# A change to a kernel

A Trainium2 kernel in raw Bass. Each change is traced through the code before it is run; then its result is given, and at the end why.

## The inputs

From the reference program:

~~~python
D_MODEL = 1024
BATCH = 1
SEQ = 1024
DEPTH = 1
DEC_BATCH = 8
DEC_SEQ = 4
PAST_LEN = 8192
PAGE_SIZE = 128
D_RG = D_MODEL
RG_BLOCKS = 8
RG_BLOCK_W = D_RG // RG_BLOCKS
RG_C = 8.0
CONV_W = 4
D_SSD = D_MODEL
SSD_HEAD_DIM = 64
SSD_HEADS = D_SSD // SSD_HEAD_DIM
SSD_GROUPS = 2
SSD_STATE = 128
SSD_CHUNK = 128
D_SSD_CONV = D_SSD + 2 * SSD_GROUPS * SSD_STATE
D_XA = D_MODEL
MEM_HEADS = 4
MEM_HEAD_DIM = D_XA // MEM_HEADS
N_MEM = 256
D_MIX = D_RG + D_SSD + D_XA
IN_SIZES = (D_RG, D_RG, D_SSD_CONV, D_SSD, SSD_HEADS, D_XA, D_XA)
D_IN = sum(IN_SIZES)
DEEPNORM_ALPHA = (2 * DEPTH) ** 0.25
DEEPNORM_BETA = (8 * DEPTH) ** -0.25
LN_EPS = 1e-5
RMS_EPS = 1e-5
kernel_name = 'hymba_style_rglru_ssd_memxattn_step'
~~~

The reference program's inputs, by name, type and shape:

~~~text
x_prompt: float32 [1, 1024, 1024]
x_sample: float32 [8, 4, 1024]
mem_prompt: float32 [1, 256, 1024]
state_rg_conv: float32 [1, 8, 3, 1024]
state_rg_h: float32 [1, 8, 1024]
state_ssd_conv: float32 [1, 8, 3, 1536]
state_ssd_h: float32 [1, 8, 16, 64, 128]
cache_mem_k: float32 [1, 8, 256, 4, 256]
cache_mem_v: float32 [1, 8, 256, 4, 256]
w_in: float32 [1, 1024, 6672]
rg_conv_w: float32 [1, 4, 1024]
rg_conv_b: float32 [1, 1024]
w_rg_a: float32 [1, 8, 128, 128]
b_rg_a: float32 [1, 1024]
w_rg_i: float32 [1, 8, 128, 128]
b_rg_i: float32 [1, 1024]
rg_lambda: float32 [1, 1024]
ssd_conv_w: float32 [1, 4, 1536]
ssd_conv_b: float32 [1, 1536]
ssd_dt_bias: float32 [1, 16]
ssd_a_log: float32 [1, 16]
ssd_d: float32 [1, 16]
ssd_norm_g: float32 [1, 1024]
w_mem_k: float32 [1, 1024, 1024]
w_mem_v: float32 [1, 1024, 1024]
w_out: float32 [1, 3072, 1024]
ln_g: float32 [1, 1024]
ln_b: float32 [1, 1024]
~~~

## The kernel

This version passes the check below. Parts that the changes do not touch are left out, as marked.

~~~python
from contextlib import ExitStack
import concourse.bass as bass
from concourse import mybir
import numpy as np
F32 = mybir.dt.float32
F32R = mybir.dt.float32r
ALU = mybir.AluOpType
ACT = mybir.ActivationFunctionType
AX = mybir.AxisListType
P = 128
D = 1024
NT = D // P
SEQ, NB, DS = 1024, 8, 4
ST = NB * DS
T = SEQ + ST
CW = T // 3
LP = SEQ - 2 * CW
# ... lines 18 to 20 left out
XBC = 12
NG, HG, HD, NS = 2, 8, 64, 128
NH = NG * HG
Q = 128
NC = SEQ // Q
MH, MD, NM = 4, 256, 256
# ... lines 27 to 29 left out
UNIT = 1024
RAW, SLOTS = 3, 3
D_BCAST, D_TURN = 10, 13
STEPS = 2 * NC + NG
HALVES = 2 * NC
AHEAD = SLOTS - 1
PARTS = 4
U_RG = 0
U_ORG = U_RG + 2 * NT
U_XBC = U_ORG + 8
U_Z = U_XBC + XBC
U_OSSD = U_Z + 3 * NT
U_Q = U_OSSD + 8
U_XG = U_Q + NT
U_OXA = U_XG + NT
UNITS = U_OXA + 8
J_RG = 0
J_DT = J_RG + 2 * NT
J_XBC = J_DT + 1
J_Z = J_XBC + XBC
# ... lines 50 to 57 left out
IN_SHAPES = dict(
    xT=(P, NT, T), memT=(P, NT, NM), w_stream=(UNITS, P, UNIT), w_dt=(P, NT, NH),
    rg_par=(P, NT, 8), rg_state=(P, NT, NB * K1), rg_h0=(P, NT, NB), w_rg=(NT, P, 2, P),
# ... lines 61 to 66 stand in the diff
    h_sample=(NB, P, D), mem_kT=(P, NT, NM), mem_v=(P, 2, D),
)
class Steps:
    def __init__(self, eng, sem):
        self.eng, self.sem, self.n = eng, sem, 0
    def did(self, ins):
        ins.then_inc(self.sem, 1)
        self.n += 1
    def settle(self):
        self.eng.wait_ge(self.sem, self.n)
# ... lines 77 to 80 left out
def hybrid_step(nc, A, O):
    with ExitStack() as top:
        def sem(name):
            return top.enter_context(nc.semaphore(name))
        def sb(stack, name, shape, dt=F32):
            return stack.enter_context(nc.sbuf_tensor(name, shape, dt))
# ... lines 87 to 96 left out
        x_area = sb(top, "x_area", [P, 2 * NT * T])
        with ExitStack() as c:
# ... lines 99 to 111 stand in the diff
        s_acs = sb(cg, "s_acs", [P, T], F32R)
        s_tok = sb(cg, "s_tok", [P, NTT, 48])
        s_dec = sb(cg, "s_dec", [P, 16, NH])
        s_sel = sb(cg, "s_sel", [P, NH, HD], F32R)
        s_nsel = sb(cg, "s_nsel", [P, NH], F32R)
# ... lines 117 to 141 left out
        with ExitStack() as c:
            d_ts = sb(c, "d_ts", [48, T])
            d_da = sb(c, "d_da", [NH, T])
            d_acum = sb(c, "d_acum", [NH, T])
# ... lines 146 to 149 left out
            d_dg = d_lw[:, 0:16 * NH].rearrange("p (a b) -> p a b", b=NH)
            d_ones = d_lw[:, 16 * NH:16 * NH + P]
# ... lines 152 to 176 stand in the diff
        e_xd3 = whi[0:3 * ST, free, :].rearrange("p (g c) -> p g c", g=NG)
        e_bt3 = wlo[0:3 * ST, free, 0:NG * NS].rearrange("p (g n) -> p g n", g=NG)
        cg.close()
        with ExitStack() as cx:
            kT = sb(cx, "kT", [P, NT, NM])
            vm = sb(cx, "vm", [P, 2, D])
            m_raw = vm[:].rearrange("p a (k m) -> p (a k) m", m=NM)
            with ExitStack() as c:
                z_t = sb(c, "z_t", [P, T])
# ... lines 186 to 214 left out
        proj_ready = sem("proj_ready")
        proj_evac = sem("proj_evac")
        gate_tanh = sem("gate_tanh")
        gate_used = sem("gate_used")
# ... lines 219 to 238 left out
        dw_in, d_in = sem("dw_in"), sem("d_in")
        d_hi, d_lo = sem("d_hi"), sem("d_lo")
# ... lines 241 to 245 left out
        k_turned = sem("k_turned")
        k_seg, k_bcast = sem("k_seg"), sem("k_bcast")
# ... lines 248 to 253 stand in the diff
        e_hi, e_lo = sem("e_hi"), sem("e_lo")
        e_b, e_hm = sem("e_b"), sem("e_hm")
# ... lines 256 to 262 stand in the diff
        ln_var, ln_std, ln_norm, ln_y = sem("ln_var"), sem("ln_std"), sem("ln_norm"), sem("ln_y")
        m_in, m_hid, m_lod, kt_ready, kt_evac = sem("m_in"), sem("m_hid"), sem("m_lod"), sem("kt_ready"), sem("kt_evac")
        v_unit, v_evac = sem("v_unit"), sem("v_evac")
# ... lines 266 to 268 left out
        b_in = [sem("b_in0"), sem("b_in1")]
# ... lines 270 to 275 stand in the diff
                    return out_ready, 3 * NT * s + 3 * (n - first) + 3
            if n < U_ORG:
                return proj_ready, 3 * (J_RG + n - U_RG + 1)
# ... lines 279 to 288 stand in the diff
        lo_by_dve = (0, 1, U_OSSD)
# ... lines 290 to 325 left out
        def _(sp):
            loaded = [0]
            def load_units(upto):
                first, loaded[0] = loaded[0], max(loaded[0], upto)
                for n in range(first, upto):
                    if n >= RAW:
                        sp.wait_ge(*split_ready(n - RAW))
                    sp.dma_start(wraw[:, n % RAW, :], A["w_stream"][n]).then_inc(unit_landed[n % RAW], 16)
# ... lines 334 to 347 left out
            for i in range(NT):
                if i >= 2:
                    sp.wait_ge(rg_gates, 6 * (i - 1))
                sp.dma_start(r_w[:, i % 2, :], A["w_rg"][i].rearrange("p a c -> p (a c)")).then_inc(rw_in[i % 2], 16)
                load_units(2 * i + 2 + RAW)
            load_units(U_ORG + AHEAD)
            enter_after(sp, "R")
# ... lines 355 to 362 stand in the diff
            for n in range(U_Z + AHEAD - RAW, U_Z + AHEAD):
                sp.wait_ge(*split_ready(n))
            def load_state(b):
                sp.dma_start(e_h[:, b % 2, :], A["h0T"][b]).then_inc(hs_in[b % 2], 16)
            def store_state(b):
                sp.wait_ge(e_hd, NG * (b + 1))
                sp.dma_start(O["h_sample"][b], e_h[:, b % 2, :]).then_inc(hs_out[b % 2], 16)
# ... lines 370 to 390 left out
            def load_cache(n):
                if n >= 2:
                    sp.wait_ge(b_used, n - 1)
                src = A["cache_k"][n] if n < NB else A["cache_v"][n - NB]
# ... lines 395 to 411 left out
        def _(pool):
            def lo_units(a, b):
                for n in range(a, b):
                    if n in lo_by_dve:
                        continue
                    pool.wait_ge(hi_done, n + 1)
                    nc.gpsimd.tensor_tensor(lo_of(n), wraw[:, n % RAW, :], hi_of(n).bitcast(F32),
                                            ALU.subtract).then_inc(lo_done, 1)
# ... lines 420 to 426 left out
            gtt = nc.gpsimd.tensor_tensor
            def decayed_x(e):
                q, tt = step_shape(e)
# ... lines 430 to 440 left out
            def decay_prompt_state(e):
                g = e % 2
# ... lines 443 to 448 stand in the diff
            for e in range(STEPS):
                if e >= 2:
# ... lines 451 to 457 left out
                    pool.wait_ge(k_turned, e + 1)
# ... lines 459 to 475 stand in the diff
                    if ob > 1:
                        pool.wait_ge(ln_acc, (NT - 1) * i + ob - 1)
                    gtt(o_acc[:, i, 0:w], o_acc[:, i, 0:w] if ob > 1 else o_res[:, 0, c0:c0 + w], o_res[:, ob, c0:c0 + w],
                        ALU.add).then_inc(ln_acc, 1)
        @block.tensor
        def _(pe):
            mm = nc.tensor.matmul
# ... lines 483 to 508 left out
            def project_unit(j, n, bank_free, beside=lambda i: None):
                pe.wait_ge(*split_ready(n))
                project(j, whi[:, n % SLOTS, :], wlo[:, n % SLOTS, :], P, bank_free, beside)
            def project_all(j, n, tiles, freed, before, phase, first_free):
                for k in range(tiles):
                    if k == 1:
                        enter_after(pe, phase)
                    def bank_free(c):
# ... lines 517 to 637 left out
            def after_recurrence(ob, c):
                pe.wait_ge(*((proj_evac, 3 * NT + c + 1) if ob else (gate_used, 3 * (NT - 1) + c + 1)))
            out_project(0, U_ORG, 1, after_recurrence, ssd_prelude)
# ... lines 641 to 646 stand in the diff
                tk = slice(tt * P, tt * P + q)
                mask = s_maskr if e >= 2 else s_smaskr
                if e == 0:
                    pe.wait_ge(proj_evac, 3 * (NT + 1 + XBC))
# ... lines 651 to 658 stand in the diff
                for t in range(4):
                    nc.tensor.transpose(bank[0:q, 0, t * P:(t + 1) * P], mix[:, 4 * g + t, tk], ident[:])
# ... lines 661 to 665 left out
                mm(bank[0:q, 1, P:P + q], bc[:, g, tk], bc[:, 2 + g, tk], start=True, stop=True).then_inc(k_turned, 1)
                if e:
                    pe.wait_ge(k_exp, e)
                banks = 1 if q < Q else 2
                hn = HG // banks
# ... lines 671 to 676 stand in the diff
                    mm(o, s_acs[:, tk], s_nsel[:, h0:h0 + hn].unsqueeze(2).to_broadcast([P, hn, q]),
                       start=False, stop=False, skip_group_check=True)
# ... lines 679 to 693 left out
            def finish_step(e):
                q, tt = step_shape(e)
                g = e % 2
                if e:
                    pe.wait_ge(k_yd, e)
                if e >= 2:
                    pe.wait_ge(*((k_hd, e - 3) if e >= 4 else (k_zero, 1)))
                    for t in range(4):
                        mm(bank[:, 4, t * Q:(t + 1) * Q], k_h[:, (4 * g + t) * P:(4 * g + t + 1) * P],
                           bc[:, 2 + g, tt * P:tt * P + Q], start=True, stop=True)
                pe.wait_ge(k_m, e + 1)
# ... lines 705 to 715 stand in the diff
            for e in range(STEPS):
# ... lines 717 to 721 left out
            def memory_keys(t, n):
                if t >= 2:
                    pe.wait_ge(kt_evac, t - 1)
                for k in range(NT):
                    if t == 0 and k % 4 == 0:
                        pe.wait_ge(m_lod, k // 4 + 1)
                    last = split_product(bank[:, 6 + t % 2, 0:NM], whi[:, n % SLOTS, k * P:(k + 1) * P],
                                         wlo[:, n % SLOTS, k * P:(k + 1) * P], m_h[:, k, :], m_l[:, k, :],
                                         k == 0, k == NT - 1)
                last.then_inc(kt_ready, 1)
            def memory_values(half, j, n):
                if j == 0:
                    pe.wait_ge(*((v_evac, 1) if half else (kt_evac, NT)))
                for mt in range(2):
                    for k in (2 * j, 2 * j + 1):
                        wc = slice((k % 2) * 512, (k % 2) * 512 + 512)
                        last = split_product(bank[:, 6 + mt, :], m_h[:, k, mt * P:(mt + 1) * P],
                                             m_l[:, k, mt * P:(mt + 1) * P], whi[:, n % SLOTS, wc],
                                             wlo[:, n % SLOTS, wc], k == 0, k == NT - 1)
                last.then_inc(v_unit, 1)
            def square_sums(g, thirds=range(3)):
                pe.wait_ge(const_set, 1)
                pe.wait_ge(gate_used, 3 * NT + (12 if g == 0 else 21))
                for c in thirds:
# ... lines 746 to 774 stand in the diff
            leave_phase(pe)
            project_all(J_Q, U_Q, NT, proj_evac, 3 * (NT + 1 + XBC), "O1", lambda b: bank_added(1, b))
# ... lines 777 to 835 left out
            for k in range(NT):
                def bank_free(c):
# ... lines 838 to 861 left out
        def _(act):
# ... lines 863 to 865 left out
            def hi_units(upto):
                for n in range(his[0], min(upto, UNITS)):
                    act.wait_ge(unit_landed[n % RAW], 16 * (n // RAW + 1))
                    if n >= SLOTS:
                        act.wait_ge(*((proj_ready, 3 * (J_XG + NT)) if n >= U_OXA + SLOTS else unit_used(n - SLOTS)))
                    fn(hi_of(n), wraw[:, n % RAW, :], ACT.Copy).then_inc(hi_done, 1)
                his[0] = max(his[0], min(upto, UNITS))
# ... lines 873 to 884 left out
            def gate_thirds(j, dst):
                for c in range(3):
                    act.wait_ge(proj_ready, 3 * j + c + 1)
                    fn(dst[:, CW * c:CW * c + CW], bank[:, 3 * (j % 2) + c, 0:CW], ACT.Tanh, scale=0.5).then_inc(gate_tanh, 1)
# ... lines 889 to 931 left out
            for i in range(NT):
# ... lines 933 to 956 left out
                fn(r_xpad[:, cols], r_t[:, cols], ACT.Sqrt, scale=-0.25).then_inc(rg_root, 1)
            end_phase(act, "R")
            def ssd_prelude(q):
                if q == -1:
                    act.wait_ge(d_zero, 1)
                    act.wait_ge(dw_in, 96)
                    for c in range(3):
                        act.wait_ge(proj_ready, 3 * J_DT + c + 1)
# ... lines 965 to 971 stand in the diff
                    own.did(fn(s_nsel[:], d_c3[:], ACT.Copy, scale=-1.0))
# ... lines 973 to 975 left out
                if q == 2:
                    softplus_log(1, d_acum[:], d_lw[:])
# ... lines 978 to 983 stand in the diff
                if q == 8:
# ... lines 985 to 990 left out
            ssd_prelude(-1)
# ... lines 992 to 998 stand in the diff
                    evac_padded(J_XBC + k, c, c_xpad)
                hi_units(min(U_XBC + k + SLOTS + 1, U_Z + AHEAD))
                for i, cols in enumerate(conv_parts(k)):
# ... lines 1002 to 1004 left out
                    cols = slice(K1 + cols.start, K1 + cols.stop)
                    fn(c_t[:, cols], c_y[:, k % 2, cols], ACT.Tanh).then_inc(c_tanh, 1)
# ... lines 1007 to 1014 stand in the diff
                    fn(k_L[:, e % 2].rearrange("p (a h) i -> p a (h i)", a=2), bank[:, 2:4, :], ACT.Exp).then_inc(k_exp, 1)
                else:
# ... lines 1017 to 1025 stand in the diff
                    fn(e_bt3[0:ST, e, :], e_bt[:, e, :], ACT.Copy)
                    fn(e_bt3[ST:2 * ST, e, :], e_bt[:, e, :], ACT.Copy)
# ... lines 1028 to 1030 left out
                    fn(e_xd3[2 * ST:3 * ST, e, :], xd, ACT.Copy).then_inc(e_hi, 1)
# ... lines 1032 to 1034 left out
            def deviations(g, thirds=range(3)):
                for c in thirds:
                    act.wait_ge(z_sum, 3 * g + c + 1)
                    fn(z_ss[:, g, CW * c:CW * c + CW], bank[:, 3 * ((J_Z + 5 + 3 * g) % 2) + c, 0:CW], ACT.Sqrt,
                       scale=1.0 / (4 * P), bias=eps[:, 0:1]).then_inc(z_std, 1)
# ... lines 1040 to 1042 left out
            for k in range(NT):
                if k:
                    act.wait_ge(gate_mixed, NT + k)
                if k == 0:
                    act.wait_ge(m_in, 16)
                    for h in (0, 4):
                        fn(m_h[:, h:h + 4, :], m_raw[:, h:h + 4, :], ACT.Copy).then_inc(m_hid, 1)
                if k == NT - 1:
                    act.wait_ge(z_ssd, 5)
                    for c in range(3):
                        cols = slice(CW * c, CW * c + CW)
                        act.wait_ge(proj_ready, 3 * (J_Z + k) + c + 1)
# ... lines 1055 to 1064 stand in the diff
                    if k == 5:
                        act.wait_ge(z_ssd, 3)
# ... lines 1067 to 1077 stand in the diff
                    for n in range(3 * NT, 3 * NT + PARTS):
# ... lines 1079 to 1086 stand in the diff
                    last.then_inc(v_evac, 1)
            deviations(1, (2,))
# ... lines 1089 to 1160 left out
        def _(dve):
            own = Steps(dve, dve_step)
            tt_, ts_, stt = nc.vector.tensor_tensor, nc.vector.tensor_scalar, nc.vector.scalar_tensor_tensor
            copy = nc.vector.tensor_copy
# ... lines 1165 to 1190 left out
            def gate_thirds(j, n, buf, kept=None):
                for c in range(3):
                    dve.wait_ge(gate_tanh, 3 * n + c + 1)
                    cols = slice(CW * c, CW * c + CW)
                    if c == 2 and kept is not None:
                        own.did(stt(kept, buf[:, SEQ:T], 1.0, bank[:, 3 * (j % 2) + c, LP:CW], ALU.add, ALU.mult))
                        cols = slice(CW * c, SEQ)
                    stt(buf[:, cols], buf[:, cols], 1.0, bank[:, 3 * (j % 2) + c, 0:cols.stop - cols.start], ALU.add,
                        ALU.mult).then_inc(gate_used, 1)
                dve.wait_ge(gate_used, 3 * n + 3)
# ... lines 1201 to 1208 left out
            def out_steps(s, after_step=lambda q: None):
                n0 = 3 * NT * s
                for q in range(3 * NT):
# ... lines 1212 to 1214 left out
                    part = o_part[s][:, n % PARTS, :]
# ... lines 1216 to 1266 left out
            def ssd_prelude(q):
                r = "p (c i) -> p c i"
                if q == 0:
                    dve.wait_ge(proj_evac, 3 * NT + 3)
# ... lines 1271 to 1275 left out
                elif q == 4:
                    own.did(nc.vector.memset(d_ones, 1.0))
# ... lines 1278 to 1284 stand in the diff
                        nc.vector.tensor_tensor_scan(d_acum[:, k * P:k * P + m], keep, d_da[:, k * P:k * P + m], 0.0,
                                                     ALU.mult, ALU.add).then_inc(d_acum_ready, 1)
# ... lines 1287 to 1289 left out
                    copy(d_al[:, NC:16], sample(d_acum)[:, :, DS - 1]).then_inc(d_last, 1)
                elif q == 7:
                    dve.wait_ge(d_last, 1)
                    for cols, al, i in ((slice(0, SEQ), d_al[:, 0:NC], Q), (slice(SEQ, T), d_al[:, NC:16], DS)):
                        last = tt_(d_da[:, cols].rearrange(r, i=i), al.unsqueeze(2).to_broadcast([NH, 8, i]),
                                   d_acum[:, cols].rearrange(r, i=i), ALU.subtract)
                        if i == Q:
                            own.did(last)
# ... lines 1298 to 1304 stand in the diff
                        d_el[:].unsqueeze(2).to_broadcast([NH, 16, NH]), ALU.mult).then_inc(d_diag, 1)
                elif q == D_BCAST + 2:
                    dve.wait_ge(d_bcast, 1)
                    copy(s_dec[:].rearrange("p a b -> p (a b)"), bank[:, 7, 0:16 * NH]).then_inc(d_free, 1)
# ... lines 1309 to 1319 left out
            def finish_xbc(k, i=0):
# ... lines 1321 to 1323 left out
                part = conv_parts(k)[i]
# ... lines 1325 to 1350 left out
            def decays(e):
                q, tt = step_shape(e)
                g = e % 2
                dve.wait_ge(k_turned, e + 1)
# ... lines 1355 to 1357 left out
                if e >= 4:
# ... lines 1359 to 1373 stand in the diff
                    h = e_h[:, b % 2, 512 * g:512 * g + 512]
                    tt_(h, h, bank[:, 6, :], ALU.add).then_inc(e_hd, 1)
                dve.wait_ge(k_exp, e + 1)
                L = step_decays(e)
                tt_(L, L, bank[0:q, 1, P:P + q].unsqueeze(1).to_broadcast([q, HG, q]), ALU.mult).then_inc(k_m, 1)
            def finish_step(e):
                q, tt = step_shape(e)
                g = e % 2
                dve.wait_ge(k_y, e + 1)
# ... lines 1383 to 1399 stand in the diff
                    h = k_h[:, 512 * g:512 * g + 512]
                    tt_(h, h, bank[:, 6, :], ALU.add).then_inc(k_hd, 1)
            def split_sample_step(e):
                dve.wait_ge(e_hi, e + 1)
                own.did(tt_(e_bt3[2 * ST:3 * ST, e, :], e_bt[:, e, :], e_bt3[0:ST, e, :].bitcast(F32), ALU.subtract))
                tt_(e_xd3[ST:2 * ST, e, :], e_xd[:, e].rearrange("p h d -> p (h d)"), e_xd3[0:ST, e, :].bitcast(F32),
                    ALU.subtract).then_inc(e_lo, 1)
            for e in range(STEPS):
                decays(e)
                if e:
                    finish_step(e - 1)
# ... lines 1411 to 1416 stand in the diff
                    cols = slice(CW * c, CW * c + CW)
# ... lines 1418 to 1420 left out
            def add_last_squares(c):
                cols = slice(CW * c, CW * c + CW)
                dve.wait_ge(z_sqd, NT + c)
                tt_(z_ss[:, 1, cols], z_ss[:, 1, cols], z_sq[:, cols], ALU.add).then_inc(z_last, 1)
# ... lines 1425 to 1442 left out
            for k in range(NT):
                if k == 0:
                    dve.wait_ge(stored, 64)
                    for h in (0, 4):
                        dve.wait_ge(m_hid, h // 4 + 1)
                        tt_(m_l[:, h:h + 4, :], m_raw[:, h:h + 4, :], m_h[:, h:h + 4, :].bitcast(F32),
                            ALU.subtract).then_inc(m_lod, 1)
# ... lines 1450 to 1456 stand in the diff
                    for i in range(4):
# ... lines 1458 to 1571 left out
OFFSETS = dict(rg_x=0, rg_gate=D, xbc=2 * D, z=2 * D + XBC * P, dt=3 * D + XBC * P, q=3 * D + XBC * P + NH)
# ... lines 1573 to 1576 left out
def lay_out(i):
    w_in, w_out, w_k, w_v = i["w_in"][0], i["w_out"][0], i["w_mem_k"][0], i["w_mem_v"][0]
    def channel_unit(w, c):
        return w[:, c:c + P].reshape(NT, P, P).transpose(1, 0, 2).reshape(P, UNIT)
    def token_unit(w, half, j):
        return w[2 * P * j:2 * P * (j + 1), 512 * half:512 * half + 512].reshape(2, P, 512).transpose(1, 0, 2).reshape(P, UNIT)
    stream = []
    for t in range(NT):
        stream += [channel_unit(w_in, OFFSETS["rg_x"] + t * P), channel_unit(w_in, OFFSETS["rg_gate"] + t * P)]
# ... lines 1586 to 1593 stand in the diff
    stream += [channel_unit(w_out[2 * D:3 * D], t * P) for t in range(NT)]
# ... lines 1595 to 1604 left out
    return dict(
# ... lines 1606 to 1618 left out
        cache_v=i["cache_mem_v"][0].reshape(NB, 2, P, D).transpose(0, 2, 1, 3),
# ... lines 1620 to 1625 stand in the diff
    from concourse import bacc
# ... lines 1627 to 1629 left out
    A = {k: nc.dram_tensor(f"in_{k}", s, F32, kind="ExternalInput").ap() for k, s in IN_SHAPES.items()}
# ... lines 1631 to 1646 left out
~~~

## The check

Each version is built for the chip and then run in the instruction-level simulator with its race detector on. The run must end, and the outputs must be finite and agree with the reference within bounds. A version can fail by a data race, a semaphore race, a deadlock, NaN or inf, wrong values, a read of memory that it has not written, or a refusal by the build. The simulator fills memory that was never written with NaN and refuses most reads of bytes that still belong to an earlier tile. The race detector takes semaphore waits and drains, with what follows from them, as order. Queue order serves between TensorE's matmuls and transposes, except in the row-tile case below; on another engine it does not order a compute instruction's write after an earlier compute instruction's read, whatever the distance. It also counts as data races, when nothing orders them, two engines on one PSUM bank and 32-partition quadrant, reads included; two matmuls from different row tiles of one tiling mode into one bank and quadrant; and two Pool instructions in which different Q7 cores both read or both write the same 16 partitions, the cores being counted from each operand's start partition. A wait on an engine's compute instruction covers its earlier compute instructions. Most reads of SBUF or PSUM bytes last written under another tensor's name are refused, padding included.

## Change 1, to the kernel above

~~~diff
--- before.py
+++ after.py
@@ -61,6 +61,7 @@
     ssd_par=(P, XBC, 5), ssd_state=(P, XBC, NB * K1), head_par=(NH, 2), chan_par=(P, NT, 2),
     h0T=(NB, P, D), cache_k=(NB, P, NT, NM), cache_v=(NB, P, 2, D), ln=(P, NT, 2),
     c_ident=(P, P), c_mask=(P, P), c_smask=(ST, ST), c_sel=(P, NH), c_keep=(NH, Q + ST), c_batch=(3 * ST, NB),
+    c_chunk=(P, NC),
 )
 OUT_SHAPES = dict(
     y=(P, NT, T), rg_edge=(P, NT, 27), rg_last=(P, NT, 9), ssd_edge=(P, XBC, 27), h_prompt=(P, D),
@@ -99,13 +100,18 @@
             ml = sb(c, "ml", [P, NT, T], F32R)
         mix = sb(top, "mix", [P, NT, T])
         wraw = sb(top, "wraw", [P, RAW, UNIT])
+        with ExitStack() as c:
+            w_room = sb(c, "w_room", [P, SLOTS, UNIT])
         whi = sb(top, "whi", [P, SLOTS, UNIT], F32R)
         wlo = sb(top, "wlo", [P, SLOTS, UNIT], F32R)
         ident = sb(top, "ident", [P, P])
         identr = sb(top, "identr", [P, P], F32R)
         bank = top.enter_context(nc.psum_tensor("bank", [P, 8, 512], F32))
         scratch = nc.dram_tensor("partial", [P, NT, T], F32, kind="Internal").ap()
+        acum_rows = nc.dram_tensor("acum_rows", [2, NH, SEQ], F32, kind="Internal").ap()
         s_cp = sb(top, "s_cp", [P, NT, 2])
+        z_0s = sb(top, "z_0s", [P, ST])
+        z_0 = w_room[:, U_Z % SLOTS, :]
         ones = sb(top, "ones", [P, P])
         eps = sb(top, "eps", [P, 1])
         cg = top.enter_context(ExitStack())
@@ -152,25 +158,29 @@
             d_c1 = sb(c, "d_c1", [P, P])
             d_c2 = sb(c, "d_c2", [ST, ST])
             d_c3 = sb(c, "d_c3", [P, NH])
+            d_c4 = sb(c, "d_c4", [P, NC])
             o_part0 = sb(c, "o_part0", [P, PARTS, CW])
             o_mh0 = sb(c, "o_mh0", [P, NT, T], F32R)
         with ExitStack() as cs:
             bc = sb(cs, "bc", [P, 4, T])
+            k_n = sb(cs, "k_n", [P, NG, 2, 4 * Q], F32R)
             with ExitStack() as c:
                 c_t = sb(c, "c_t", [P, PADW + 1])
+                k_nr = sb(c, "k_nr", [P, NG, 2, 4 * Q])
                 c_edge = sb(c, "c_edge", [P, XBC, 27])
                 c_y = sb(c, "c_y", [P, 2, PADW + 1])
                 c_xpad = sb(c, "c_xpad", [P, PADW + 1])
             k_h = sb(cs, "k_h", [P, D])
             k_L = sb(cs, "k_L", [P, 2, HG, Q])
-            k_EA = sb(cs, "k_EA", [P, 4, Q])
+            k_EA = sb(cs, "k_EA", [P, 2, 4, Q])
+            k_sk = sb(cs, "k_sk", [P, 2, 4, Q])
             k_xs = sb(cs, "k_xs", [P, 2, HG, HD])
             k_xd = sb(cs, "k_xd", [P, 2, HG, HD])
             k_bt = sb(cs, "k_bt", [P, 2, Q])
             e_EA = sb(cs, "e_EA", [P, NG, 4, ST])
             e_bt = sb(cs, "e_bt", [ST, NG, NS])
             e_bm = sb(cs, "e_bm", [3 * ST, 2, NS], F32R)
-            e_y = sb(cs, "e_y", [P, 4, DS])
+            e_y = sb(cs, "e_y", [P, 2, 4, DS])
         e_h = wraw[:, 0:2, :]
         e_xd = wraw[0:ST, 2, :].rearrange("p (g h d) -> p g h d", g=NG, h=HG)
         free = (U_Z + AHEAD) % SLOTS
@@ -248,6 +258,9 @@
         k_y, k_st = sem("k_y"), sem("k_st")
         k_exp, k_ea = sem("k_exp"), sem("k_ea")
         k_zero = sem("k_zero")
+        d_low, rows_out, chunk_in, k_fill, k_rows = sem("d_low"), sem("rows_out"), sem("chunk_in"), sem("k_fill"), sem("k_rows")
+        k_btc, k_skip, k_out = sem("k_btc"), sem("k_skip"), sem("k_out")
+        e_yd, e_ya = sem("e_yd"), sem("e_ya")
         k_xt, k_m = sem("k_xt"), sem("k_m")
         k_yd, k_hd = sem("k_yd"), sem("k_hd")
         k_dec, k_hm = sem("k_dec"), sem("k_hm")
@@ -256,7 +269,7 @@
         e_st, e_hd = sem("e_st"), sem("e_hd")
         hs_in = [sem(f"hs_in{i}") for i in range(2)]
         hs_out = [sem(f"hs_out{i}") for i in range(2)]
-        z_sqd, z_ssd, z_last, z_gated = sem("z_sqd"), sem("z_ssd"), sem("z_last"), sem("z_gated")
+        z_sqd, z_ssd, z_last, z_gated, z0_evac = sem("z_sqd"), sem("z_ssd"), sem("z_last"), sem("z_gated"), sem("z0_evac")
         z_sum, z_std, z_g = sem("z_sum"), sem("z_std"), sem("z_g")
         ln_in, ln_acc, ln_mean = sem("ln_in"), sem("ln_acc"), sem("ln_mean")
         ln_off, ln_sqd, ln_sq = sem("ln_off"), sem("ln_sqd"), sem("ln_sq")
@@ -270,6 +283,10 @@
         b_q_ready, b_used, b_m, b_e, b_n, b_t, b_te = (sem("b_q_ready"), sem("b_used"), sem("b_m"), sem("b_e"),
                                                        sem("b_n"), sem("b_t"), sem("b_te"))
         b_out, b_ot = sem("b_out"), sem("b_ot")
+        def z_unit(k):
+            return U_Z if k == 0 else U_Z + 3 * k - 2
+        def memory_unit(i):
+            return U_Z + 3 * (i // 2) + 2 + i % 2 if i < 2 * NT - 2 else U_OSSD - 2 * NT + i
         def unit_used(n):
             for first, s in ((U_ORG, 0), (U_OSSD, 1), (U_OXA, 2)):
                 if first <= n < first + 8:
@@ -279,10 +296,11 @@
             if n < U_Z:
                 return proj_ready, 3 * (J_XBC + n - U_XBC + 1)
             if n < U_OSSD:
-                k, i = (n - U_Z) // 3, (n - U_Z) % 3
-                if i == 0:
-                    return proj_ready, 3 * (J_Z + k + 1)
-                return (kt_ready, 2 * k + i) if k < 4 else (v_unit, 2 * (k - 4) + i)
+                for k in range(NT):
+                    if n == z_unit(k):
+                        return proj_ready, 3 * (J_Z + k + 1)
+                i = [i for i in range(2 * NT) if memory_unit(i) == n][0]
+                return (kt_ready, i + 1) if i < NT else (v_unit, i - NT + 1)
             return proj_ready, 3 * (J_Q + n - U_Q + 1)
         phases = {name: i + 1 for i, name in enumerate(
             ("R", "O0", "C", "K", "O1", "X"))}
@@ -355,8 +373,23 @@
             sp.dma_start(O["rg_edge"], r_edge[:]).then_inc(stored, 16)
             sp.dma_start(O["rg_last"], r_last[:]).then_inc(stored, 16)
             for dst, src in ((d_keep[:], A["c_keep"]), (d_c1[:], A["c_mask"]), (d_c2[:], A["c_smask"]),
-                             (d_c3[:], A["c_sel"])):
+                             (d_c3[:], A["c_sel"]), (d_c4[:], A["c_chunk"])):
                 sp.dma_start(dst, src).then_inc(d_in, 16)
+            load_units(U_XBC + RAW)
+            sp.wait_ge(d_hi, 2)
+            sp.wait_ge(d_low, 1)
+            for part in range(2):
+                sp.dma_start(acum_rows[part], s_acs[32 * part:32 * part + NH, 0:SEQ].bitcast(F32)).then_inc(rows_out, 16)
+            load_units(U_XBC + RAW + 1)
+            sp.wait_ge(rows_out, 32)
+            sp.wait_ge(k_fill, 1)
+            for part in range(2):
+                for a in range(2):
+                    r = 64 + 2 * NC * part + NC * a
+                    for g in range(NG):
+                        rows = acum_rows[part, HG * g + a:HG * g + HG:2, :].rearrange("t (c i) -> c t i", i=Q)
+                        sp.dma_start(k_nr[r:r + NC, g, a, :].rearrange("c (t i) -> c t i", i=Q),
+                                     rows).then_inc(chunk_in, 16)
             load_units(U_Z + AHEAD)
             sp.wait_ge(c_edges, 1)
             sp.dma_start(O["ssd_edge"], c_edge[:]).then_inc(stored, 16)
@@ -443,6 +476,18 @@
                 pool.wait_ge(k_y, e + 1)
                 pool.wait_ge(*((k_hd, e - 3) if e >= 4 else (k_zero, 1)))
                 decay_state(k_h[:, 512 * g:512 * g + 512], (e - 2) // 2, g, k_hm)
+            def add_sample_y(e):
+                b, g = (e - 2) // 2, e % 2
+                pool.wait_ge(e_yd, e - 1)
+                if b == 0:
+                    pool.wait_ge(k_yd, g + 1)
+                y = mix[:, 4 * g:4 * g + 4, SEQ + DS * b:SEQ + DS * (b + 1)]
+                gtt(y, y, e_y[:, e % 2], ALU.add).then_inc(e_ya, 1)
+            def add_skip(e):
+                g, tt = e % 2, (e - 2) // 2
+                pool.wait_ge(k_skip, e - 1)
+                pool.wait_ge(k_yd, e + 1)
+                gtt(mix[:, 4 * g:4 * g + 4, tt * P:tt * P + Q], k_EA[:, e % 2], k_sk[:, e % 2], ALU.add).then_inc(k_out, 1)
             enter_after(pool, "C")
             nc.gpsimd.memset(k_h[:], 0.0).then_inc(k_zero, 1)
             pool.wait_ge(*split_ready(U_Z + AHEAD - 1))
@@ -459,17 +504,23 @@
                     pool.wait_ge(hs_in[b % 2], 16 * (b // 2 + 1))
                     decay_state(e_h[:, b % 2, 512 * g:512 * g + 512], NC + b, g, e_hm)
                 decayed_x(e)
+                if e >= 2:
+                    add_sample_y(e)
                 if e > 2:
                     decay_prompt_state(e - 1)
+                    add_skip(e - 1)
             decay_prompt_state(STEPS - 1)
+            add_skip(STEPS - 1)
             for k in range(NT):
-                lo_units(U_Z + AHEAD + 3 * k, U_Z + AHEAD + 3 * k + 3)
+                lo_units(U_Z + 3 * k + 1 if k else U_Z + AHEAD, U_Z + 3 * k + (2 if k else 4))
                 if k % 4 and k < NT - 1:
                     pool.wait_ge(z_sqd, k + 1)
                     if k % 4 > 1:
                         pool.wait_ge(z_ssd, k - 1 - k // 4)
                     nc.gpsimd.tensor_tensor(z_ss[:, k // 4, :], z_ss[:, k // 4, :], z_sq[:], ALU.add).then_inc(z_ssd, 1)
-            lo_units(U_OSSD + AHEAD, UNITS)
+                if k:
+                    lo_units(U_Z + 3 * k + 2, U_Z + 3 * k + 4)
+            lo_units(U_OSSD + 1, UNITS)
             for i, (c0, w) in enumerate(LN_COLS):
                 for ob in range(1, NT - (i == LN_LAST)):
                     pool.wait_ge(out_added, 6 * NT + NT * i + ob + 1)
@@ -641,6 +692,7 @@
             leave_phase(pe)
             project_all(J_XBC, U_XBC, XBC, proj_evac, 3 * (NT + 1), "O0", lambda b: bank_added(0, b))
             leave_phase(pe)
+            project_unit(J_Z, U_Z, lambda c: pe.wait_ge(proj_evac, 3 * (NT + 1) + 3 * (XBC - 2) + c + 1))
             def before_scan(e):
                 q, tt = step_shape(e)
                 g = e % 2
@@ -651,8 +703,13 @@
                     pe.wait_ge(c_out, XBC - 1)
                 else:
                     pe.wait_ge(k_m, e)
+                if e >= 3:
+                    pe.wait_ge(k_btc, e - 2)
                 if e == 1:
+                    pe.wait_ge(z0_evac, 3)
                     enter_after(pe, "C")
+                if e == 2:
+                    pe.wait_ge(k_rows, 1)
                 b = (e - 2) // 2
                 if e >= 2:
                     pe.wait_ge(hs_in[b % 2], 16 * (b // 2 + 1))
@@ -671,6 +728,11 @@
                 for b in range(banks):
                     h0 = HG * g + hn * b
                     o = bank[0:q, 2 + b, 0:hn * q]
+                    if e >= 2:
+                        mm(o, s_acs[:, tk], k_n[:, g, b, :], start=True, stop=False, skip_group_check=True)
+                        last = mm(o, identr[:], mask[:].unsqueeze(1).to_broadcast([q, hn, q]),
+                                  start=False, stop=True, skip_group_check=True)
+                        continue
                     for h in range(hn):
                         mm(bank[0:q, 2 + b, h * q:(h + 1) * q], s_sel[:, h0 + h, 0:1].to_broadcast([P, q]),
                            s_acs[:, tk], start=(h == 0), stop=False, skip_group_check=True)
@@ -705,11 +767,13 @@
                 decayed = step_decays(e)
                 for h in range(HG):
                     r = HD * (h % 2)
-                    last = mm(bank[r:r + HD, 5, (h // 2) * q:(h // 2 + 1) * q], k_xs[0:q, g, h, :], decayed[:, h, :],
+                    last = mm(bank[r:r + HD, 5, (h // 2) * q:(h // 2 + 1) * q], k_xs[0:q, g, h, :],
+                              decayed[:, h if e < 2 else 4 * (h % 2) + h // 2, :],
                               start=True, stop=True)
                 last.then_inc(k_y, 1)
                 if e >= 2:
                     pe.wait_ge(k_dec, e + 1)
+                    pe.wait_ge(k_btc, e - 1)
                     pe.wait_ge(*((e_hd, e) if e < STEPS - 1 else (k_hd, e - 2)))
                     mm(bank[:, 6, :], k_bt[:, g, :], k_xd[:, g].rearrange("p h d -> p (h d)"),
                        start=True, stop=True).then_inc(k_st, 1)
@@ -746,29 +810,33 @@
                     pe.wait_ge(*((z_last, c + 1) if g else (z_ssd, 3)))
                     mm(bank[:, 3 * ((J_Z + 5 + 3 * g) % 2) + c, 0:CW], ones[:], z_ss[:, g, CW * c:CW * c + CW],
                        start=True, stop=True).then_inc(z_sum, 1)
-            for k in range(NT):
+            for k in range(1, NT):
                 def bank_free(c):
-                    if k == 0:
-                        pe.wait_ge(*((k_yd, STEPS) if c else (k_exp, STEPS)))
-                    if k >= 2:
+                    if k == 1:
+                        pe.wait_ge(*((k_xt, STEPS), (k_m, STEPS), (k_exp, STEPS))[c])
+                        if c == 1:
+                            pe.wait_ge(k_btc, 2 * NC)
+                            pe.wait_ge(e_yd, 2 * NC)
+                    if k == 2 and c == 0:
+                        pe.wait_ge(k_yd, STEPS)
+                    if k > 2:
                         pe.wait_ge(gate_used, 3 * NT + 3 * (k - 2) + c + 1)
                     if k == 5:
                         pe.wait_ge(z_std, c + 1)
-                project_unit(J_Z + k, U_Z + 3 * k, bank_free)
-                if k == 0:
+                project_unit(J_Z + k, z_unit(k), bank_free)
+                if k == 1:
                     enter_after(pe, "K")
                 if k == 4:
                     square_sums(0)
-                for i in range(2):
-                    n = U_Z + 3 * k + 1 + i
+                for i in range(2 * k - 2, 2 * k if k < NT - 1 else 2 * NT):
+                    n = memory_unit(i)
                     pe.wait_ge(*split_ready(n))
-                    if k < 4:
-                        memory_keys(2 * k + i, n)
+                    if i < NT:
+                        memory_keys(i, n)
                     else:
-                        v = 2 * (k - 4) + i
-                        memory_values(v // 4, v % 4, n)
-                    if k == NT - 1:
-                        square_sums(1, (2,) if i else (0, 1))
+                        memory_values((i - NT) // 4, (i - NT) % 4, n)
+                    if k == NT - 1 and i < 2 * NT - 2:
+                        square_sums(1, (2,) if i % 2 else (0, 1))
             def after_gate(ob, c):
                 pe.wait_ge(*((gate_used, 6 * NT - 2 + c) if ob else (z_std, 3 + c + 1)))
             out_project(1, U_OSSD, 2, after_gate)
@@ -965,7 +1033,7 @@
                         fn(d_ts[0:NH, CW * c:CW * c + CW], bank[0:NH, 3 * (J_DT % 2) + c, 0:CW], ACT.Identity,
                            bias=d_hp[:, 0:1]).then_inc(proj_evac, 1)
                 if q == 0:
-                    act.wait_ge(d_in, 64)
+                    act.wait_ge(d_in, 80)
                     own.did(fn(s_maskr[:], d_c1[:], ACT.Copy))
                     own.did(fn(s_smaskr[:], d_c2[:], ACT.Copy))
                     own.did(fn(s_sel[:], d_c3[:].unsqueeze(2).to_broadcast([P, NH, HD]), ACT.Copy))
@@ -978,6 +1046,8 @@
                 if q == 7:
                     act.wait_ge(d_acum_ready, NC + 1)
                     act.wait_ge(const_set, 3)
+                    own.did(fn(s_acs[64:96, 0:SEQ].rearrange("p (c i) -> p c i", i=Q),
+                               d_c4[64:96, :].unsqueeze(2).to_broadcast([32, NC, Q]), ACT.Copy))
                     fn(s_acs[0:NH, :], d_acum[:], ACT.Copy).then_inc(d_hi, 1)
                     act.wait_ge(d_last, 1)
                     fn(d_el[:], d_al[:], ACT.Exp).then_inc(d_exp, 1)
@@ -992,7 +1062,16 @@
             hi_units(U_ORG + SLOTS)
             out_steps(0, U_ORG, U_Z + AHEAD, ssd_prelude)
             end_phase(act, "O0")
+            for g in range(NG):
+                for a in range(2):
+                    last = fn(k_n[:, g, a, :].rearrange("p (t i) -> p t i", i=Q),
+                              s_nsel[:, HG * g + a:HG * g + HG:2].bitcast(F32).unsqueeze(2).to_broadcast([P, 4, Q]), ACT.Copy)
+            fn(k_nr[64:96].rearrange("p g a c -> p (g a c)"),
+               s_nsel[64:96, 0:1].bitcast(F32).to_broadcast([32, 8 * NG * Q]), ACT.Copy).then_inc(k_fill, 1)
             for k in range(XBC):
+                if k == 3:
+                    act.wait_ge(chunk_in, 16 * 8)
+                    fn(k_n[64:96], k_nr[64:96], ACT.Copy).then_inc(k_rows, 1)
                 if k:
                     act.wait_ge(c_conv, k)
                 for c in range(3):
@@ -1007,8 +1086,27 @@
             end_phase(act, "C")
             for e in range(STEPS):
                 q, _ = step_shape(e)
+                g = e % 2
                 if e == 0:
+                    act.wait_ge(proj_ready, 3 * J_Z + 3)
+                    for c in range(3):
+                        src = bank[:, 3 * (J_Z % 2) + c, 0:CW]
+                        if c == 2:
+                            fn(z_0s[:], src[:, LP:CW], ACT.Copy)
+                            src = src[:, 0:LP]
+                        fn(z_0[:, CW * c:min(CW * c + CW, SEQ)], src, ACT.Copy).then_inc(z0_evac, 1)
                     act.wait_ge(stored, 48)
+                if e >= 2:
+                    if e >= 4:
+                        act.wait_ge(k_out, e - 3)
+                    for t in range(4):
+                        tk = slice(P * ((e - 2) // 2), P * ((e - 2) // 2) + P)
+                        last = fn(k_sk[:, g, t, :], mix[:, 4 * g + t, tk], ACT.Copy, scale=s_cp[:, 4 * g + t, 0:1])
+                    last.then_inc(k_skip, 1)
+                    act.wait_ge(k_turned, e + 1)
+                    if e >= 4:
+                        act.wait_ge(k_st, e - 3)
+                    fn(k_bt[:, g, :], bank[:, 1, 0:P], ACT.Copy).then_inc(k_btc, 1)
                 act.wait_ge(k_seg, e + 1)
                 if e >= 2:
                     act.wait_ge(k_y, e - 1)
@@ -1017,9 +1115,7 @@
                     fn(step_decays(e), bank[0:ST, 2, 0:HG * ST].rearrange("p (h i) -> p h i", h=HG),
                        ACT.Exp).then_inc(k_exp, 1)
                 act.wait_ge(k_bcast, e + 1)
-                if e >= 3:
-                    act.wait_ge(k_yd, e)
-                fn(k_EA[:] if e >= 2 else e_EA[:, e], bank[:, 7, 0:4 * q].rearrange("p (t i) -> p t i", t=4),
+                fn(k_EA[:, g] if e >= 2 else e_EA[:, e], bank[:, 7, 0:4 * q].rearrange("p (t i) -> p t i", t=4),
                    ACT.Exp).then_inc(k_ea, 1)
                 if e < 2:
                     act.wait_ge(k_m, e + 1)
@@ -1055,10 +1151,16 @@
                         fn(z_t[:, cols], bank[:, 3 * ((J_Z + k) % 2) + c, 0:CW], ACT.Tanh, scale=0.5).then_inc(gate_tanh, 1)
                         act.wait_ge(*((z_gated, c + 1) if c < 2 else (gate_mixed, 2 * NT)))
                         fn(z_sq[:, cols], mix[:, k, cols], ACT.Square).then_inc(z_sqd, 1)
-                    hi_units(U_OSSD + 1)
+                    hi_units(U_Z + 3 * k + 2)
                 else:
-                    gate_thirds(J_Z + k, z_t)
-                    hi_units(min(U_Z + 3 * k + SLOTS + 1, U_OSSD + AHEAD))
+                    if k:
+                        gate_thirds(J_Z + k, z_t)
+                    else:
+                        fn(z_t[:, 0:SEQ], z_0, ACT.Tanh, scale=0.5).then_inc(gate_tanh, 1)
+                        fn(z_t[:, SEQ:T], z_0s[:], ACT.Tanh, scale=0.5).then_inc(gate_tanh, 2)
+                        hi_units(U_Z + 3)
+                        act.wait_ge(gate_used, 3 * NT + 3)
+                    hi_units(U_Z + 3 * k + (2 if k else 4))
                     act.wait_ge(gate_mixed, NT + k + 1)
                     if k % 4 > 1:
                         act.wait_ge(z_ssd, k - 1 - k // 4)
@@ -1067,11 +1169,11 @@
                     fn(z_sq[:] if k % 4 else z_ss[:, k // 4, :], mix[:, k, :], ACT.Square).then_inc(z_sqd, 1)
                 if k == 4:
                     deviations(0)
-                for i in range(2):
-                    if k < 4:
-                        act.wait_ge(kt_ready, 2 * k + i + 1)
-                        fn(kT[:, 2 * k + i, :], bank[:, 6 + i, 0:NM], ACT.Copy).then_inc(kt_evac, 1)
-                    hi_units(min(U_Z + 3 * k + SLOTS + 2 + i, U_OSSD + AHEAD))
+                for i in range(2 if k else 0):
+                    if k <= 4:
+                        act.wait_ge(kt_ready, 2 * k - 2 + i + 1)
+                        fn(kT[:, 2 * k - 2 + i, :], bank[:, 6 + i, 0:NM], ACT.Copy).then_inc(kt_evac, 1)
+                    hi_units(U_Z + 3 * k + 3 + i)
                     if k in (5, 6):
                         scaled_hi(2 * (k - 5) + i)
                 if k == 4:
@@ -1079,8 +1181,10 @@
                         load_part(n)
                 if k == 7:
                     deviations(1, (0, 1))
-                if k in (5, 7):
-                    half = (k - 5) // 2
+                if k in (6, 7):
+                    half = k - 6
+                    if half:
+                        hi_units(U_OSSD + AHEAD)
                     act.wait_ge(v_unit, 4 * (half + 1))
                     for mt in range(2):
                         last = fn(vm[:, mt, 512 * half:512 * half + 512], bank[:, 6 + mt, :], ACT.Copy)
@@ -1278,7 +1382,7 @@
                     own.did(ts_(d_da[:], d_ts[0:NH, :], d_hp[:, 2:3], -1.0, ALU.mult, ALU.mult))
                     own.settle()
                 elif q == 6:
-                    dve.wait_ge(d_in, 64)
+                    dve.wait_ge(d_in, 80)
                     for k in range(NTT):
                         m = min(P, T - k * P)
                         keep = d_keep[:, 0:Q] if k < NC else d_keep[:, Q:Q + ST]
@@ -1298,7 +1402,7 @@
                     last.then_inc(d_rows, 1)
                     dve.wait_ge(d_hi, 2)
                     dve.wait_ge(const_set, 3)
-                    own.did(tt_(s_acs[32:48, :], d_acum[:], s_acs[0:NH, :].bitcast(F32), ALU.subtract))
+                    tt_(s_acs[32:48, :], d_acum[:], s_acs[0:NH, :].bitcast(F32), ALU.subtract).then_inc(d_low, 1)
                     dve.wait_ge(d_exp, 1)
                     dve.wait_ge(ident_in, 16)
                     tt_(d_dg, ident[0:NH, 0:NH].unsqueeze(1).to_broadcast([NH, 16, NH]),
@@ -1359,15 +1463,16 @@
                     dve.wait_ge(k_st, e - 3)
                 tt_(k_xs[0:q, g], bank[0:q, 0, :].rearrange("p (h d) -> p h d", h=HG),
                     s_tok[0:q, tt, HG * g:HG * g + HG].unsqueeze(2).to_broadcast([q, HG, HD]), ALU.mult).then_inc(k_xt, 1)
-                own.did(copy(k_bt[:, g, :] if e >= 2 else e_bt[:, g, :], bank[0:q, 1, 0:P]))
+                if e < 2:
+                    own.did(copy(e_bt[:, g, :], bank[0:q, 1, 0:P]))
                 if e >= 2:
                     b = (e - 2) // 2
                     mine = slice(b * DS, (b + 1) * DS)
-                    own.did(tt_(e_y[:], e_EA[:, g, :, mine], bank[:, 1, 2 * P:2 * P + 4 * DS].rearrange(
-                        "p (t i) -> p t i", t=4), ALU.mult))
-                    own.settle()
-                    y = mix[:, 4 * g:4 * g + 4, SEQ:T][:, :, mine]
-                    own.did(tt_(y, y, e_y[:], ALU.add))
+                    if e >= 4:
+                        dve.wait_ge(e_ya, e - 3)
+                    dve.wait_ge(k_btc, e - 1)
+                    tt_(e_y[:, g], e_EA[:, g, :, mine], bank[:, 1, 2 * P:2 * P + 4 * DS].rearrange(
+                        "p (t i) -> p t i", t=4), ALU.mult).then_inc(e_yd, 1)
                 if e >= 2:
                     dve.wait_ge(e_st, e - 1)
                     dve.wait_ge(e_hm, e - 1)
@@ -1383,17 +1488,16 @@
                 within = bank[:, 5, 0:4 * q].rearrange("p (t i) -> p t i", t=4)
                 if e >= 2:
                     dve.wait_ge(k_ea, e + 1)
-                    own.did(tt_(k_EA[:], k_EA[:], bank[:, 4, :].rearrange("p (t i) -> p t i", t=4), ALU.mult))
+                    own.did(tt_(k_EA[:, g], k_EA[:, g], bank[:, 4, :].rearrange("p (t i) -> p t i", t=4), ALU.mult))
                     own.settle()
-                    own.did(tt_(k_EA[:], k_EA[:], within, ALU.add))
-                    own.settle()
-                    within = k_EA
-                for t in range(4):
+                    tt_(k_EA[:, g], k_EA[:, g], within, ALU.add).then_inc(k_yd, 1)
+                for t in range(4 if e < 2 else 0):
                     x = mix[:, 4 * g + t, tt * P:tt * P + q]
                     last = stt(x, x, s_cp[:, 4 * g + t, 0:1], within[:, t, :], ALU.mult, ALU.add)
                     if t < 3:
                         own.did(last)
-                last.then_inc(k_yd, 1)
+                    else:
+                        last.then_inc(k_yd, 1)
                 if e >= 2:
                     dve.wait_ge(k_st, e - 1)
                     dve.wait_ge(k_hm, e - 1)
@@ -1411,6 +1515,8 @@
                 if 1 <= e <= 2:
                     split_sample_step(e - 1)
             finish_step(STEPS - 1)
+            dve.wait_ge(k_out, 2 * NC)
+            dve.wait_ge(e_ya, 2 * NC)
             end_phase(dve, "K")
             def inverse_rms(g):
                 for c in range(3):
@@ -1450,7 +1556,14 @@
                 if k == NT - 1:
                     last_gate()
                     continue
-                gate_thirds(J_Z + k, NT + k, z_t)
+                if k:
+                    gate_thirds(J_Z + k, NT + k, z_t)
+                else:
+                    dve.wait_ge(gate_tanh, 3 * NT + 1)
+                    stt(z_t[:, 0:SEQ], z_t[:, 0:SEQ], 1.0, z_0, ALU.add, ALU.mult).then_inc(gate_used, 1)
+                    dve.wait_ge(gate_tanh, 3 * NT + 3)
+                    stt(z_t[:, SEQ:T], z_t[:, SEQ:T], 1.0, z_0s[:], ALU.add, ALU.mult).then_inc(gate_used, 2)
+                    dve.wait_ge(gate_used, 3 * NT + 3)
                 stt(mix[:, k, :], mix[:, k, :], 0.5, z_t[:], ALU.mult, ALU.mult).then_inc(gate_mixed, 1)
                 if k == 4:
                     inverse_rms(0)
@@ -1586,8 +1699,10 @@
     stream += [channel_unit(w_out[0:D], t * P) for t in range(NT)]
     stream += [channel_unit(w_in, OFFSETS["xbc"] + t * P) for t in range(XBC)]
     memory = [channel_unit(w_k, t * P) for t in range(NT)] + [token_unit(w_v, h, j) for h in range(2) for j in range(4)]
-    for t in range(NT):
-        stream += [channel_unit(w_in, OFFSETS["z"] + t * P)] + memory[2 * t:2 * t + 2]
+    stream += [channel_unit(w_in, OFFSETS["z"])]
+    for t in range(1, NT):
+        stream += [channel_unit(w_in, OFFSETS["z"] + t * P)] + memory[2 * t - 2:2 * t]
+    stream += memory[2 * NT - 2:]
     stream += [channel_unit(w_out[D:2 * D], t * P) for t in range(NT)]
     stream += [channel_unit(w_in, OFFSETS["q"] + t * P) for t in range(NT)]
     stream += [channel_unit(w_in, OFFSETS["xa_gate"] + t * P) for t in range(NT)]
@@ -1620,6 +1735,7 @@
         ln=tiles_of_channels(np.concatenate([i["ln_g"], i["ln_b"]])),
         c_ident=np.eye(P, dtype=f), c_mask=np.where(upper, f(0), f(-1e30)),
         c_smask=np.where(upper[0:ST, 0:ST] & same, f(0), f(-1e30)), c_sel=sel, c_keep=keep,
+        c_chunk=np.concatenate([np.zeros((64, NC), f), np.tile(np.eye(NC, dtype=f), (4, 1)), np.zeros((32, NC), f)]),
         c_batch=np.tile(np.arange(ST)[:, None] // DS == np.arange(NB)[None, :], (3, 1)).astype(f),
     )
 def kernel(**inputs):
~~~

### Trace

1. The hunks in order.
 - Inputs gain `c_chunk` (P, NC).
 - `w_room` is a closed scope whose space `whi` then takes. `z_0 = w_room[:, U_Z % SLOTS, :]` therefore names bytes of a `whi` slot. `z_0s` and the DRAM tensor `acum_rows` are new.
 - `d_c4`, `k_n`, `k_nr` and `k_sk` are new; `k_EA` and `e_y` become double-buffered.
 - New semaphores: `d_low, rows_out, chunk_in, k_fill, k_rows, k_btc, k_skip, k_out, e_yd, e_ya, z0_evac`.
 - The unit order changes through `z_unit`, `memory_unit`, `unit_used` and `lay_out`.
 - SP stores `s_acs` rows to DRAM and loads them into `k_nr`.
 - Pool gains `add_sample_y` and `add_skip`; its `lo_units` ranges move.
 - PE projects z unit 0 before the scan, and forms prompt segments with two wide matmuls.
 - ACT takes over the `k_bt` copy, `k_sk`, `k_n`, and the evacuation of z 0.

2. Unit order. U_RG=0, U_ORG=16, U_XBC=24, U_Z=36, U_OSSD=36+24+8-8=60. `z_unit`: 36, 37, 40, 43, 46, 49, 52, 55. `memory_unit(i)` for i<14: 38, 39, 41, 42, ..., 56, 57; i=14 gives 60-16+14=58, i=15 gives 59. `lay_out` emits z0, then z_t with two memory units, then the last two. The maps agree.

3. `z_0`: U_Z%3=0, so slot 0 of `w_room`, at the base of `whi`, since `w_room` closes just before `whi` is allocated with the same per-partition size of 12288 bytes. Unit 36 is in `whi` slot 0. ACT writes `z_0` after `proj_ready >= 3*J_Z+3`, hence after PE has finished reading unit 36. The next `whi` writer of slot 0 is unit 39. `free = (36+2)%3 = 2` serves the sample buffers, so slot 0 does not meet them. Is 39 written only after `z_0` is last read? For k=0 ACT runs `hi_units(U_Z + 3)`, units up to 38, then waits `gate_used >= 3*NT+3`, which DVE reaches after its stt over `z_0`; only then `hi_units(U_Z+4)` writes unit 39. Earlier calls must stay below 39: `min(U_XBC+k+SLOTS+1, U_Z+AHEAD)` stops at 38 exclusive, `out_steps` likewise. Closed. Name rule: `z_0` is written and read under `w_room`; unit 39 is written afresh under `whi`.

4. Unit 38 goes to slot 2, used by the e_* buffers; `hi_units(39)` at k=0 runs after the K phase. ACT waits `unit_landed` and `unit_used(35)`. Does 38 overwrite `e_xd3` still being read? ACT reached it after its phase-K work, whose own end lines are unseen. SP's `load_units` for 38 writes `wraw[:, 2]`, where `e_xd` was; SP's lines before it are left out. Pool's `lo_units(38, 40)` at k=0 comes after `hi_done`.

5. Pool ranges: k=0 gives (38, 40); k=1 gives (40, 41), then (41, 43); k=2 gives (43, 44), (44, 46); k=7 gives (58, 59), (59, 61). Then `lo_units(61, UNITS)`. Unit 60, U_OSSD, is in `lo_by_dve` and skipped. Continuous.

 ACT: k=0 up to 40; k=1 up to 41, then 42, 42+1=43 by i=0,1 (`U_Z+3k+3+i` = 42, 43); k=2 up to 44, 45, 46; k=7: 59, 60, 61; then AHEAD. Can `hi_units` stall on a use that needs ACT first? At k=1, unit 40 needs `unit_used(37)`, `proj_ready` of z1, which PE gives. Unit 41 needs unit 38, `kt_ready` 1; ACT does it after waiting `kt_ready>=1`; unit 42 needs `kt_ready` 2. Each is on time. In the k=7 block `hi_units(59)`: unit 58 needs 55 (z7), done. i=0: unit 59 needs 56, `v_unit` for i=12, index 5. PE's `memory_values(1, 0)` at i=12 waits `v_evac 1`, given by ACT at k=6 after `v_unit 4`. `v_unit` 4 needs i=11, unit 54, processed by PE at k=6 (i=10, 11). ACT split 54 at k=6 i=0, before the v wait. Closed. At k=7 the half-1 path does `hi_units(62)`: unit 61 needs 58, which is i=14, split already. `v_unit 8` needs i=15. Good.

6. PE at k=7: i=12, 13 each call `square_sums(1, ...)`: (0, 1) for i=12 and (2,) for i=13, which wait `z_last`. ACT's `deviations(1, (0, 1))` follows `hi_units(60)`, `hi_units(61)`. Unit 60 needs 57, `v_unit` for i=13: PE does `memory_values` for i=12, square_sums (0, 1), then i=13. `z_last` 1, 2 come from DVE after `z_sqd`, which ACT issued earlier in k=7. No cycle.

7. kT banks: ACT at k=1..4 handles t=2k-2+i with bank 6+i. PE t alternates 6+t%2. Matching. At k=4, t=6, 7: `kt_evac` reaches 8, and PE's `memory_values(0, 0)` at i=8, k=5, waits `kt_evac, NT`. `scaled_hi` for k in (5, 6) comes with kT already complete.

8. Bank release for z projections. J_Z parity: J_Z = 16+1+12 = 29, so z0 uses banks 3-5, and z1 (30) banks 0-2. z0 waits `proj_evac` 27+30+c+1 = 58+c, the unit J_XBC+10 (even offset: J=27, odd, banks 3-5). Good. Then scan step e=0: its banks 0, 1 wait `proj_evac 63`. Step 0's `finish_step(0)` writes bank 4 only for e>=2, and bank 5 in `finish_step(0)`, after `before_scan(1)` waits `z0_evac 3`. Does any step-0 scan write reach banks 3-5 before that? The transposes and segments use banks 0-3: with banks=1 for the sample, bank 2; `before_scan(0)` therefore misses bank 3.

 The z1 matmul at c=0 writes bank 0: waits `k_xt STEPS`. c=1 is bank 1: `k_m`, `k_btc 16`, `e_yd 16`. c=2 is bank 2: `k_exp` 18. z2 into banks 3-5: bank 3 covered by `k_exp`, 4 and 5 by `k_yd`. z3 (k=3) waits gate_used for k=1. Counter check: z0 raises `gate_used` 1+2, `gate_tanh` 1+2, keeping 3 per unit.

9. The wide segments. `k_n[:, g, b, :]` holds rows 0-47 from `s_nsel` column a (broadcast over i), heads HG*g+a, step 2: bank b holds odd/even heads, matching `4*(h%2)+h//2` in `finish_step`. DVE's use of L multiplies all heads by one G. Rows 64-95: `s_acs` is a chunk one-hot from `c_chunk`, rows tiling eye(8) four times, and `k_nr` holds acum of t, chunk c, in part and a. For a row r = 64+16*part+8*a+c.

 The fill: `k_nr[64:96]` first gets `s_nsel[64:96, 0:1]`, zero if `c_sel` rows there are zero; then DMA overwrites all 32 rows? For each (part, a) rows of 8 are written only at `[:, g, a, :]`, so column a' != a stays at the fill. Needed: zero there. The selection `sel` is left out, but its rows 64 to 95 must be zero for the segment.

 Sign: L is exp(acum_i - acum_j). The output at [j partition, (h, i)] is sum over K of s_acs[K, j]·k_n[K, ...]: -acum_j + acum_i. Correct. Mask is added by `identr`, at stop. Start covers the whole bank of 512 columns.

10. Is `s_acs[64:96]` harmless to old users? `s_sel`/`s_nsel` are zero there, so one-hot times zero is zero. ACT's write of 64:96 covers 0:SEQ after `const_set 3`; the sample columns stay as set. ACT then writes rows 0:16 with `d_hi`, whose wait covers the earlier write. `d_hi, 2` is the second ACT marker, seen on DVE as before.

 The high/low rows: SP waits `d_hi 2` and `d_low 1`, stores 16 rows each with 32 credits; loads wait `rows_out 32` and `k_fill`. Eight DMAs make 128; ACT waits `16*8`. Source `rows`: slice HG*g+a : HG*g+HG : 2 gives 4 heads (a=1: 1, 3, 5, 7). Destination splits match, [8, 4, 128].

 `d_low` replaced an `own.did`; any later `own.settle` no longer covers that tensor_tensor, but PE's readers need it. 11. The overlay of `k_n`. Scope `cs` reuses the bytes of the `d_*`/`o_*` scope, and ACT writes `k_n` straight after `end_phase(act, "O0")`. The body of `end_phase` is left out. After `end_phase(act, "C")` ACT likewise writes `k_L`, over the bytes of the closed inner scope, so the call must hold ACT for the others. The second writing of `k_n[64:96]` follows `chunk_in`, which follows `k_fill`, an ACT increment later than the first fills: ordered.

 `k_nr` pushes `c_edge` up. With `c_t` near 4336 bytes, `c_edge` begins near 12528, now beneath `k_EA` (12288 on). Is its DMA read done? ACT's first `k_EA` write, at e=2, follows `stored, 48` at e=0. Pool's early memset of `k_h` covers only bytes 0-4095, within `c_t`.

12. Scan buffers by hand.
 - `k_bt[g]`, step 4: ACT waits `k_st 1`, the matmul of step 2. PE's read waits `k_btc e-1`.
 - Bank 1: DVE's read of sample y waits `k_btc, e - 1`, so ACT and DVE do not meet; PE rewrites it after `k_m e` and `k_btc e-2`, and `k_m` follows the `e_y` read on DVE.
 - `k_EA[g]`/`k_sk[g]`, step 4: ACT waits `k_out 1`, Pool's add for step 2.
 - `e_y[g]`: `e_ya e-3`, right by the same count.
 - Pool overwrites `mix` after `k_yd e+1`, which follows `k_y`, hence PE's transposes, and `k_skip`, hence ACT's read.
 - For b=0, `k_yd, g+1` orders Pool after DVE's sample skip.
 - DVE leaves K only after `k_out 16` and `e_ya 16`.

13. Is there a ring of waits? ACT step e needs `k_out` of step e-2, which needs `k_yd` of e-2, made by DVE in its loop e-1, whose `k_exp` comes from ACT step e-1. Pool's loop e waits `e_yd` of step e, issued by DVE ahead of its `e_st` and `e_hm` waits. No ring. SP blocks on `d_hi`, having loaded units up to 26; ACT cannot need 27 before 24 is used. At XBC k=0 unit 27 suffices, and `k_fill` precedes it.

14. Increments of 2 on `gate_tanh` and `gate_used` are unusual: the Trainium skill gives compute increments as 1. The waits used (25, 27) are met only by single ordered writers, so the count is sound; a builder refusal has no printed support.

15. Forecast: no fault follows from the printed lines. The riskiest access is `z_0` inside `whi` slot 0, closed by `act.wait_ge(gate_used, 3 * NT + 3)` before unit 39. Remaining doubt lies in left-out phase lines and the SBUF total, which cannot be formed.

Verdict before the run: it passes the check (chance of passing: 75 in 100).

### Result

The version passed the check. It also gave the right result on a Trainium2 chip.

## Why change 1 passed

A near version failed with a data race:

~~~text
RaceCondition: Single-core race (core 0)
WRITE(w_room) without proper synchronization with prior op READ(whi) which is PE instruction #2771, but this WRITE is only synchronized with PE instructions through #2746.
Prior Instruction I-3897 :  PE Matmult wait:S[proj_evac]>=60 out=[dt.float32@bank_set+2560:[[4096, 128], [1, 352]]] in=[dt.float32r@xh_set+704:[[8448, 128], [1, 352]], dt.float32r@whi_set:[[3072, 128], [1, 128]]] start_tensor_calc=True stop_tensor_calc=False tile_size=(128, 128) tile_position=(0, 0) 
[cut]
~~~

From that version to this one:

~~~diff
--- before.py
+++ after.py
@@ -1089,6 +1089,6 @@
                 g = e % 2
                 if e == 0:
+                    act.wait_ge(proj_ready, 3 * J_Z + 3)
                     for c in range(3):
-                        act.wait_ge(proj_ready, 3 * J_Z + c + 1)
                         src = bank[:, 3 * (J_Z % 2) + c, 0:CW]
                         if c == 2:
~~~

The tightest place is `z_0 = w_room[:, U_Z % SLOTS, :]`. U_Z is 36 and SLOTS 3, so `z_0` occupies the bytes of `whi` slot 0, the slot that holds the weights of unit 36, which produce the data being evacuated. Each third of that projection reads those weights. An evacuated third therefore overwrites an operand that PE still needs for later thirds.

`act.wait_ge(proj_ready, 3 * J_Z + 3)` before the loop (J_Z is 29, so 90) holds ACT until the third third is complete.

The near version waited `3 * J_Z + c + 1`: 88 before the first write. Its message names the overlap, `WRITE(w_room)` against `READ(whi)`, by a matmul at `bank_set+2560`, which is bank 5, with `wait:S[proj_evac]>=60`: the third c=2. That matmul reads slot columns 0 to 127. Of the three `z_0` writes only c=0 covers them (0 to 351), so the write is c=0, by overlap; the message does not print it.

The deciding rule is in the check and the message: one engine's write must be ordered after another engine's earlier read by semaphore waits or drains, with what follows from them. The per-third waits for c=0 and c=1 order the PSUM bank, not the later thirds' reads of the weights. The near version on a chip: not run.

The trace in hindsight. The forecast was right. Step 3 decided it: ACT writes `z_0` only after `proj_ready >= 3*J_Z+3`, so after PE's last read of unit 36.

Step 5 is false in one place: "ACT split 54 at k=6 i=0". At k=5, i=1, `hi_units(U_Z + 3 * k + 3 + i)` is `hi_units(55)`, which covers unit 54. The wait on `v_unit` 4 still closes.

Step 10 is false where it says that any later `own.settle` no longer covers the `tensor_tensor` that now raises `d_low`. By the check, a wait on an engine's compute instruction covers its earlier compute instructions, so a settle after a later `own.did` on DVE covers it too.

Step 11 rested on the unprinted `end_phase` body and on a guessed `c_t` size; step 8 on unprinted loop order; step 9 on the unprinted `sel`. Step 4 left its question on unit 38 open.

The pass settles for this version the space total, the slot 2 reuse in step 4 and the increments of 2 in step 14.

To carry over. When a result is evacuated into the bytes of an operand of the same projection, check that the wait covers every matmul that still reads that operand, not only the one that filled the bank being copied.
